# A change to a kernel

A Trainium2 kernel in raw Bass. Each change is traced through the code before it is run; then its result is given, and at the end why.

## The inputs

From the reference program:

~~~python
D_MODEL = 1024
BATCH = 1
SEQ = 256
DEPTH = 1
GRID_W = 64
CTX_LEN = 256
RET_HEADS = 8
RET_QK_DIM = 128
RET_V_DIM = 256
RET_QK = RET_HEADS * RET_QK_DIM
RET_V = RET_HEADS * RET_V_DIM
RET_CHUNK = 128
ROPE_BASE = 10000.0
CONV_DIM = D_MODEL
CONV_WIDTH = 31
N_BRANCHES = 2
N_GROUPS = 4
EXPERTS_PER_GROUP = 8
N_EXPERTS = N_GROUPS * EXPERTS_PER_GROUP
EXPERT_TOP_K = 2
EXPERT_FF = 512
LN_EPS = 1e-5
ALPHA = (2.0 * DEPTH) ** 0.25
BETA = (8.0 * DEPTH) ** -0.25
Q_OFF = 0
K_OFF = Q_OFF + RET_QK
V_OFF = K_OFF + RET_QK
G_OFF = V_OFF + RET_V
GLU_OFF = G_OFF + RET_V
GATE_OFF = GLU_OFF + 2 * CONV_DIM
IN_COLS = GATE_OFF + N_BRANCHES * D_MODEL
DEPTH_2 = 2
N_MIXERS = 2
RMS_EPS = 1e-6
GMLP_EXPAND = 2
GMLP_WIDTH = GMLP_EXPAND * D_MODEL
GMLP_CHUNK = 128
GMLP_GROUPS = 8
GMLP_GROUP_WIDTH = GMLP_WIDTH // GMLP_GROUPS
HEAD_DIM = 64
HEADS_PER_GROUP = D_MODEL // HEAD_DIM
DILATED_GROUPS = ((128, 1), (512, 4), (2048, 16))
N_DIL_GROUPS = len(DILATED_GROUPS)
def setup_inputs(seed=0):
    out = dict(first_inputs(seed))
    for name, value in second_inputs(seed + 1).items():
        if name != "x":
            out[name + "_2"] = value
    return out
def setup_inputs(seed=0):
    import zlib
    import numpy as np
    out = dict(_drawn_inputs(seed))
    spreads = {}
    factors = {'b_ada': 5.249,
     'b_in': 8.0,
     'conv_dw_b': 8.0,
     'conv_ln_g': 26.051,
     'conv_ln_b': 49.476,
     'b_conv_out': 32.61,
     'b_mix_out': 21.913,
     'b_router_grp': 22.998,
     'b_router_exp': 28.041,
     'a_ln_b_2': 5.443,
     'ret_decay_fwd': 3.601,
     'ret_decay_bwd': 3.572,
     'ln1_b': 2.957,
     'ln2_b': 3.235}
    for name, (base, spread) in spreads.items():
        noise = np.random.default_rng([zlib.crc32(name.encode()), seed]).standard_normal(out[name].shape)
        drawn = base * np.exp(spread * noise) if base else spread * noise
        out[name] = __import__('jax').numpy.asarray(drawn.astype(out[name].dtype))
    for name, factor in factors.items():
        out[name] = (out[name] * factor).astype(out[name].dtype)
    return out
~~~

## The kernel

This version passes the check below. Parts that the changes do not touch are left out, as marked.

~~~python
from contextlib import ExitStack
import numpy as np
import concourse.bass as bass
from concourse import mybir
F32 = mybir.dt.float32
F32R = mybir.dt.float32r
BF16 = mybir.dt.bfloat16
ALU = mybir.AluOpType
ACT = mybir.ActivationFunctionType
AX_X = mybir.AxisListType.X
P = 128
T = 256
NT = T // P
D = 1024
KC = D // P
W = 512
HALF_K = 512
UC = HALF_K // P
H = 8
DK = 128
DV = 256
TAPS = 31
# ... lines 23 to 34 left out
RING = 6
ARENA = 53200 - RING * UC * W
FLAG_AT = 16512
RING_AT = FLAG_AT + 32
ARENA_AT = RING_AT + 4 * RING * UC * W
# ... lines 40 to 80 left out
def build(nc, a, out):
    with ExitStack() as ctx:
        sems = {}
        def S(name):
            if name not in sems:
                sems[name] = ctx.enter_context(nc.semaphore(name))
            return sems[name]
        arena = nc.alloc_sbuf_tensor_at("arena", [P, ARENA], F32, offset=ARENA_AT)
        at = [0]
        def carve(*shape, on=None):
            n = int(np.prod(shape))
            o = at[0] if on is None else on
            if on is None:
                at[0] += n
                assert at[0] <= ARENA, at[0]
            v = arena[:, o:o + n]
            if len(shape) == 2:
                v = v.rearrange("p (a b) -> p a b", a=shape[0])
            if len(shape) == 3:
                v = v.rearrange("p (a b c) -> p a b c", a=shape[0], b=shape[1])
            if len(shape) == 4:
                v = v.rearrange("p (a b c d) -> p a b c d", a=shape[0], b=shape[1], c=shape[2])
            return v, o
        def single_pass(name, *shape, on=None):
            return nc.alloc_sbuf_tensor_at(name, [P] + list(shape), F32R, offset=RING_AT if on is None else ARENA_AT + 4 * on)
        ring = nc.alloc_sbuf_tensor_at("ring", [P, RING, UC, W], F32, offset=RING_AT)
        aux, _ = carve(AUXN, W)
        x, o_x = carve(NT, D)
        XT, o_XT = carve(16, T)
        XT2, o_XT2 = carve(8, T)
        _, o_ml = carve(2048)
        z_pad, o_zp = carve(KC, T + 2 * PAD)
        tmp, o_tmp = carve(6, W)
        qT, o_qT = carve(H, T)
        kT, o_kT = carve(H, T)
        v_lat, o_v = carve(NT, H * DV)
        k_ctx, o_kc = carve(NT, D)
# ... lines 118 to 121 left out
        conv, _ = carve(KC, T, on=o_ml)
        cz, _ = carve(NT, D, on=o_zp)
        z_tok, _ = carve(2, NT, W, on=o_S + 2048)
        roped, _ = carve(2, NT, W, on=o_XT2)
        o_lo, _ = carve(NT, 4 * DV, on=o_kc)
        o_hi, _ = carve(NT, 4 * DV, on=o_XT2)
        sg, _ = carve(NT, H * DV, on=o_vc)
        gates, _ = carve(NT, 2048, on=o_v)
        mod_tail, _ = carve(3072, on=o_S)
        gate_f, _ = carve(D, on=o_kT + D)
        uT, _ = carve(16, T, on=o_v)
        x_ctx, _ = carve(NT, D, on=o_vc)
        rows16 = arena[0:32, o_tmp:o_tmp + P]
        bias_raw, _ = carve(W, on=o_tmp + 2048)
        bias_cols, _ = carve(36, on=o_tmp + 512)
        b_cols, _ = carve(2 * KC, on=o_tmp + 560)
# ... lines 138 to 179 left out
        flag = nc.alloc_sbuf_tensor_at("flag", [1, 1], mybir.dt.int32, offset=FLAG_AT)
        ps = ctx.enter_context(nc.psum_tensor("ps", [P, 8, W], F32))
        def pair(p):
            return ps[:, 2 * p:2 * p + 2, :]
# ... lines 184 to 189 left out
        def stream(name, w, cols, nk):
            first[name] = len(units)
            for t, c in enumerate(cols):
# ... lines 193 to 290 left out
        for tt in range(NT):
# ... lines 292 to 321 left out
        for tt in range(NT):
# ... lines 323 to 358 left out
        free0 = o_XT2 + 2048
        b_qT, _ = carve(2, KC, T, on=o_XT)
        b_kT, _ = carve(2, KC, T, on=free0)
        b_v, _ = carve(NT, D, on=free0 + 4096)
        b_acc, _ = carve(DIL, NT, HEADS, HD, on=free0 + 6144)
        b_z, _ = carve(NT, D, on=free0 + 12288)
        b_p, _ = carve(4, 384, on=free0 + 14336)
        b_pT, _ = carve(2, 4, 384, on=free0 + 15872)
        b_t2, _ = carve(NT, W, on=free0 + 18944)
        b_rope, _ = carve(2, NT, W, on=free0 + 19968)
        b_nm, _ = carve(DIL, NT, HEADS, on=o_sm)
        b_s, _ = carve(DIL, NT, HEADS, on=o_sm + 96)
        b_e, _ = carve(DIL, NT, HEADS, on=o_sm + 192)
        b_q, _ = carve(NT, HEADS, on=o_sm + 288)
        a_v, _ = carve(NT, 2048, on=free0)
        a_u, _ = carve(NT, 2048, on=free0 + 4096)
        a_z, _ = carve(NT, 2048, on=free0 + 8192)
        a_ws, _ = carve(KC, P, on=free0 + 12288)
        a_wsT, _ = carve(KC, P, on=free0 + 13312)
        a_tri, _ = carve(P, on=free0 + 14336)
        a_bs, _ = carve(KC, on=free0 + 14336 + P)
        a_bsr = arena[0:KC, free0 + 14600:free0 + 14600 + P]
        y2, _ = carve(NT, D, on=free0 + 6144)
        xt2_hi = single_pass("xt2_hi", KC, T, on=o_XT2)
        xt2_lo = single_pass("xt2_lo", KC, T, on=free0 + 22016)
        yt_hi = single_pass("yt_hi", 16, T, on=o_XT)
        yt_lo = single_pass("yt_lo", 16, T, on=free0)
        ot_hi = single_pass("ot_hi", KC, T, on=o_XT)
        ot_lo = single_pass("ot_lo", KC, T, on=o_XT + KC * T)
        w_hi2 = [single_pass("w_hi2_%d" % i, UC, W, on=(RING2 + i - RING) * UC * W) for i in range(2)]
        w_hi2.append(single_pass("w_hi2_2", UC, W, on=free0 + 24064))
        w_hi_ahead = [single_pass("w_hi_ahead%d" % i, UC, W, on=on) for i, on in enumerate((o_kc, o_vc))]
        ln2_g, _ = carve(D, on=o_XT + 2048)
        ln2_b, _ = carve(D, on=o_XT + 3072)
        pre0, _ = carve(D, on=o_XT2)
        gain0, _ = carve(D, on=o_bias - 512)
        bias0, _ = carve(D, on=o_cn)
        x_pre1, _ = carve(NT, D, on=o_kc)
        gain1, _ = carve(2, W, on=o_vc)
        h1, _ = carve(NT, D, on=o_vc + 2048)
        squares, _ = carve(4, NT)
        row_scale, _ = carve(2, NT)
        w_lo2 = single_pass("w_lo2", RING2, UC, W)
        ut_lo = [single_pass("ut_lo_lat", KC, T, on=o_x), single_pass("ut_lo_ctx", KC, T, on=o_cn)]
        bias_parts = single_pass("bias_parts", W, on=o_bias)
        bias_lead = single_pass("bias_lead", W, on=o_tmp + 2560)
        hot = single_pass("hot", 32, on=o_la)
        rt_lo = single_pass("rt_lo", 16, T, on=o_qT)
        cv_lo = single_pass("cv_lo", KC, T, on=o_tmp)
        o_log = o_cn + 2 * NT * T
        s_cols = [carve(KC, 2, 16, on=o_kT)[0], carve(KC, 2, 16, on=o_log)[0]]
# ... lines 410 to 416 stand in the diff
        weighted, _ = carve(T, on=free0 + 5700)
        hT, _ = carve(FF // P, SLOTS, on=free0 + 7424)
        gate_act, _ = carve(FF // P, SLOTS, on=free0 + 7936)
        gate_up_out, _ = carve(FF, on=free0 + 8192)
        ye_hi = single_pass("ye_hi", W, on=free0 + 9216)
        ye_lo = single_pass("ye_lo", W, on=free0 + 9728)
        ye, _ = carve(W, on=free0 + 9216)
        extra = [carve(UC, W, on=on)[0] for on in (o_S + 2048, o_S, o_XT2, o_XT + 2048)]
# ... lines 425 to 433 stand in the diff
        before_b = nc.alloc_sbuf_tensor_at("before_b", [P, P], BF16, offset=ARENA_AT + 4 * (free0 + 5960))
        hits_b = nc.alloc_sbuf_tensor_at("hits_b", [P, NT, NE], BF16, offset=ARENA_AT + 4 * (free0 + 6032))
        ones_b = nc.alloc_sbuf_tensor_at("ones_b", [P, P], BF16, offset=ARENA_AT + 4 * (free0 + 4736))
        spare, _ = carve(2)
        iota, _ = carve(T, on=free0 + 4352)
        before, _ = carve(P, on=free0 + 4608)
        slot_of, _ = carve(NT, NE, on=free0 + 4928)
        most, _ = carve(2, on=free0 + 4992)
        flag_f = arena[0:1, free0 + 5000:free0 + 5001]
        comb, _ = carve(NT, NE, on=free0 + 6144)
        rt, o_rt = carve(1024, on=free0 + 6300)
        h_tok, _ = carve(NT, D, on=free0 + 8192)
        assert free0 + 8192 + 2048 <= o_v + 4096
        norm_eps = [LN_EPS] * (H // 2) + [LN_EPS, LN_EPS, LN_EPS, RMS_EPS, LN_EPS, RMS_EPS, RMS_EPS, RMS_EPS]
        def suffix(rd):
            return "_b" if rd else ""
        def done_base(rd):
            return PER_ROUND * (rd - 1) if rd else n_before
        def full_of(s_, rd):
            return S("w_full%d%s" % (s_, suffix(rd) if s_ < RING2 else ""))
        def filled_times(s_, rd):
            return NE // 2 * (rd - 1) if rd and s_ < RING2 else fills_before[s_] + NE // 2 * rd
        def weights(odd, k, second=False):
            if second and not odd and k < EXTRA:
                return extra[k]
            s_ = expert_slot(odd, k)
            return ring[:, s_] if s_ < RING else homes[s_ - RING]
        MOE_NORM = H // 2 + 2
        block = ctx.enter_context(nc.Block())
        @block.sync
        def _(sp):
# ... lines 465 to 469 left out
            sp.dma_start(rows16[16:32], a["b_ada"][0:1, 0:2 * D].rearrange("o (k p) -> (o k) p", p=P)).then_inc(S("load_rows"), 16)
# ... lines 471 to 478 left out
            for part in range(2):
                for name, b in (("in", a["b_in"]), ("tail", a["b_ada"][0:1, 2 * D:6 * D]), ("conv", a["b_conv_out"]), ("mix", a["b_mix_out"])):
                    r = 32 * part + BIAS_ROWS[name]
# ... lines 482 to 511 left out
                ahead = [at_unit["tail", 1, 0], at_unit["tail", 1, 1], at_unit["tail", 2, 0]]
                if n in ahead:
                    sp.wait_ge(S("retT_turned"), 4)
                    expert_unit(0, 1, ahead.index(n), 0)
                if n == at_unit["tail", 6, 0]:
                    sp.wait_ge(S("merged"), 2)
                    for k in (4, 5):
                        expert_unit(0, 1, k, 0)
                if n == n_before - 1:
                    sp.wait_ge(S("unit_done"), end_of("conv", 1))
                    sp.wait_ge(S("mT_turned"), 2)
                    sp.dma_start(iota, a["c_iota"]).then_inc(S("load_slots"), 16)
                    sp.dma_start(before, a["c_before"]).then_inc(S("load_slots"), 16)
                if n == 3:
                    sp.dma_start(x, a["x"][0].rearrange("(t p) c -> p t c", p=P)).then_inc(S("load_x"), 16)
                if n == 5:
                    sp.dma_start(x_ctx, a["ctx"][0].rearrange("(t p) c -> p t c", p=P)).then_inc(S("load_ctx"), 16)
                if n == at_unit["glu", 1, 0]:
                    for name, v in zip(names[0:2], views[0:2]):
                        sp.dma_start(v, a[name]).then_inc(S("load_rope"), 16)
                    sp.dma_start(wr[:, :, 0:NG], a["w_router_grp"][0].rearrange("(p k) g -> p k g", p=P)).then_inc(S("load_router"), 16)
                    sp.dma_start(wr[:, :, NG:36], a["w_router_exp"][0].rearrange("(p k) g -> p k g", p=P)).then_inc(S("load_router"), 16)
                    sp.dma_start(br[:, 0:NG], a["b_router_grp"].broadcast_to([P, NG])).then_inc(S("load_router"), 16)
                    sp.dma_start(br[:, NG:36], a["b_router_exp"].broadcast_to([P, NE])).then_inc(S("load_router"), 16)
            def next_pair(e, rd):
                for odd in range(2):
                    for k in range(6):
                        sp.wait_ge(S("unit_done" + suffix(rd)), e * 6 + (done_base(rd) - 12 + 6 * odd + k + 1))
                        expert_unit(e, odd, k, rd)
            def second_pair():
                sp.wait_ge(S("h_ready"), NT)
                for k in range(2):
# ... lines 544 to 550 stand in the diff
                    expert_unit(4 if k < EXTRA else 2, 0, k, 0)
                for k in range(6):
                    sp.wait_ge(S("unit_done"), n_before + 6 + k + 1)
                    expert_unit(2, 1, k, 0)
            def third_pair():
                for odd in range(2):
                    for k in range(0 if odd else EXTRA, 6):
                        sp.wait_ge(S("unit_done"), n_before + 12 + 6 * odd + k + 1)
                        expert_unit(4, odd, k, 0)
            def first_pair():
                sp.wait_ge(S("unit_done"), end_of("mix", 1))
                for k in range(2):
                    expert_unit(0, 0, k, 0)
                expert_unit(0, 1, 3, 0)
                for k in range(2, 6):
                    sp.wait_ge(S("unit_done"), max(n for n in range(n_before) if slots_of[n] == expert_slot(0, k)) + 1)
                    expert_unit(0, 0, k, 0)
            def stream_round(rd):
                if rd == 0:
                    first_pair()
                else:
                    if rd == 1:
                        sp.wait_ge(S("unit_done"), n_before + n_moe)
                    else:
                        sp.wait_ge(S("unit_done_b"), done_base(rd))
                    for odd in range(2):
                        for k in range(6):
                            expert_unit(0, odd, k, rd)
                if rd:
                    next_pair(2, rd)
                    next_pair(4, rd)
                else:
                    second_pair()
                    third_pair()
                    for v, name in ((ln2_g, "ln2_g"), (ln2_b, "ln2_b"), (pre0, "norm_pre_2")):
                        sp.dma_start(v, a[name][0:1].broadcast_to([P, D])).then_inc(S("load_gains"), 16)
# ... lines 587 to 622 left out
        def _(pe):
# ... lines 624 to 631 left out
            def gemm_unit(name, t, j, hi, lo, nk=2, bias=None, at=0, half=None):
# ... lines 633 to 645 left out
                for tt in range(NT):
# ... lines 647 to 650 left out
                    if half is not None and j == nk - 1 and tt == 0:
                        mm.then_inc(S(half), 1)
                mm.then_inc(S("unit_done"), 1)
            def gemm_parts(name, t, key, hi, lo, nk=2, half=None):
                for j in range(nk):
                    gemm_unit(name, t, j, hi, lo, nk, half=half)
# ... lines 657 to 942 left out
            def turn_h(tt):
                pe.wait_ge(S("h_ready"), tt + 1)
                o = claim(("eT", tt))
                for k in range(KC):
                    mm = pe.transpose(o[:, k // 4, P * (k % 4):P * (k % 4 + 1)], h_moe[:, tt, P * k:P * (k + 1)], ident)
# ... lines 948 to 954 left out
            def turn_logits():
# ... lines 956 to 959 left out
                mm.then_inc(S("logits_turned"), 1)
# ... lines 961 to 976 left out
            def most_filled():
                pe.wait_ge(S("most_ready"), 1)
                claim("most")
                pe.transpose(ps[0:1, 2 * plan["most"][0], 0:P], most[:, 0:1], ident).then_inc(S("most_turned"), 1)
# ... lines 981 to 983 left out
                s_ = expert_slot(odd, k)
                if order == "second" and not odd and k < EXTRA:
                    pe.wait_ge(S("extra_full%d" % (k // 2)), 32)
                else:
                    missed = s_ in EVEN_SLOTS[:EXTRA] and order != "first" and not (rd and s_ < RING2)
                    pe.wait_ge(full_of(s_, rd), e * 8 + 16 * (filled_times(s_, rd) + 1 - missed))
            def gate_up_product(e, odd, rd, order):
                if not odd:
                    for half in range(2):
                        pe.wait_ge(S("x_half%d" % half), e + NE * rd + 2)
                for j in range(2):
                    for k in (2 * j, 2 * j + 1):
                        arrived(e, odd, k, rd, order)
                    for c in range(UC):
                        for i in range(2):
                            for q in range(2):
                                x_ = x_pair[:, UC * j + c, SLOTS * odd + 32 * q:SLOTS * odd + 32 * (q + 1)]
                                mm = pe.matmul(ps[SLOTS * i + 32 * q:SLOTS * i + 32 * (q + 1), 0, :], x_, weights(odd, 2 * j + i, order == "second")[:, c, :],
                                               start=(j == 0 and c == 0), stop=(j == 1 and c == UC - 1))
                            if c == UC - 1:
                                mm.then_inc(S("unit_done" + suffix(rd)), 1)
            def down_product(e, odd, rd, order):
                for j in range(2):
                    arrived(e, odd, 4 + j, rd, order)
                    for r in range(2):
                        for half in range(2):
                            for q in range(2):
                                mm = pe.matmul(ps[SLOTS * half + 32 * q:SLOTS * half + 32 * (q + 1), 3, :], hT[:, 2 * j + r, 32 * q:32 * (q + 1)],
                                               weights(odd, 4 + j)[:, 2 * r + half, :], start=(j == 0 and r == 0), stop=(j == 1 and r == 1))
                    mm.then_inc(S("unit_done" + suffix(rd)), 1)
            def gather(e, half, rd):
# ... lines 1015 to 1024 stand in the diff
                    for part in (ye_hi, ye_lo):
                        for j in range(2):
                            s_ = slice(SLOTS * j, SLOTS * (j + 1))
                            mm = pe.matmul(y[tt][:, j, :], selT[s_, P * tt:P * (tt + 1)], part[s_, :],
                                           start=(begin and part is ye_hi), stop=False, skip_group_check=True)
                mm.then_inc(S("scattered"), 1)
            def scatter_whole(rd):
                pe.wait_ge(S("ye_whole"), rd + 1)
                for tt in range(NT):
                    for j in range(2):
                        s_ = slice(SLOTS * j, SLOTS * (j + 1))
                        mm = pe.matmul(y[tt][:, j, :], selT[s_, P * tt:P * (tt + 1)].bitcast(F32), ye[s_, :],
                                       start=False, stop=False, skip_group_check=True)
                mm.then_inc(S("scattered"), 1)
            def expert(e, odd, rd, order="later", head=False, begin=False, tail=False):
                gi = e + (odd + NE * rd)
                gate_up_product(e, odd, rd, order)
                if not head:
                    pe.wait_ge(S("ye_hi"), e + (odd + (NE - 1) * rd))
                    pe.wait_ge(S("ye_lo"), e + (odd + (NE - 1) * rd))
                    scatter(begin)
                pe.wait_ge(S("selw_ready"), gi + 1)
                for tt in range(NT):
                    mm = pe.transpose(ps[:, 3, P * tt:P * (tt + 1)], selw[:, tt].rearrange("p a s -> p (a s)"), ident)
                mm.then_inc(S("sel_turned"), 1)
                pe.wait_ge(S("gate_up_left"), gi + 1)
                for c in range(FF // P):
                    mm = pe.transpose(ps[:, 1, P * c:P * (c + 1)], gate_up_out[:, P * c:P * (c + 1)], ident)
                mm.then_inc(S("gate_up_turned"), 1)
                if not tail:
                    gather(e + 2, odd, rd)
                pe.wait_ge(S("selT"), gi + 1)
                pe.wait_ge(S("slot_weight"), gi + 1)
                pe.wait_ge(S("hT_ready"), gi + 1)
                down_product(e, odd, rd, order)
            def experts(rd):
                gather(0, 0, rd)
                gather(0, 1, rd)
                if rd == 0:
                    most_filled()
                order = "later" if rd else "first"
                expert(0, 0, rd, order, head=True)
                expert(0, 1, rd, order, begin=(rd == 0))
                for odd in range(2):
                    expert(2, odd, rd, "later" if rd else "second")
                with pe.Fori(4, NE - 3, 2) as e:
                    for odd in range(2):
                        expert(e, odd, rd)
# ... lines 1073 to 1079 stand in the diff
            pe.wait_ge(S("flag_set"), 1)
            more = pe.value_load(flag[0:1, 0:1], min_val=0, max_val=1)
            with pe.If(more > 0):
                for rd in range(1, ROUNDS):
                    experts(rd)
                pe.wait_ge(S("hi_restored"), AHEAD)
            first_tile("a", "aT", h_tok, "a_in_ready")
            for t in range(1, 8):
                gemm_parts("a", t, ("a", t), xt2_hi, xt2_lo)
            pe.wait_ge(S("load_gmlp"), 64)
            for c in range(2):
                o = claim(("wsT", c))
                for j in range(4):
                    mm = pe.transpose(o[:, 0, P * j:P * (j + 1)], a_ws[:, 4 * c + j, :], ident)
                if c == 1:
                    mm = pe.transpose(o[:, 1, 0:KC], a_bsr, ident[0:KC, 0:KC])
                mm.then_inc(S("wsT_turned"), 1)
            pe.wait_ge(S("wsT_ready"), 2)
            pe.wait_ge(S("v_normed"), 1)
            for i in range(4):
                o = claim(("sv", i))
                for tt in range(NT):
                    for g in (2 * i, 2 * i + 1):
                        mm = pe.matmul(o[:, tt, 256 * (g % 2):256 * (g % 2 + 1)], a_wsT[:, g, :],
                                       a_v[:, tt, 256 * g:256 * (g + 1)], start=True, stop=True)
                mm.then_inc(S("sv_done"), 1)
            def turn_y(c):
                pe.wait_ge(S("y_gated"), c + 1)
                turn(("yT", c), lambda tt, j: a_z[:, tt, W * c + P * j:W * c + P * (j + 1)], "yT_turned")
            gemm_parts("a", 8, ("a", 8), xt2_hi, xt2_lo)
            for t in range(9, 12):
                gemm_parts("a", t, ("a", t), xt2_hi, xt2_lo)
# ... lines 1112 to 1117 left out
            gemm_parts("a_out", 1, ("a_out", 1), yt_hi, yt_lo, nk=4, half="y_half")
# ... lines 1119 to 1178 left out
            gemm_unit("b_out", 1, 1, ot_hi, ot_lo, half="y_half")
        @block.vector
        def _(dve):
# ... lines 1182 to 1218 left out
            def norm_gain_bias(v, g, b, chunks, begin=0):
                for c in range(begin, chunks):
                    cols = slice(W * c, W * (c + 1))
                    row = row_ready(dve, (g, c))
                    for tt in range(NT):
                        link(dve.scalar_tensor_tensor(v[:, tt, cols], v[:, tt, cols], mv[:, tt, 0:1], row, ALU.subtract, ALU.mult))
# ... lines 1225 to 1263 left out
            link(dve.tensor_tensor(lg, lg, la[:, 2, :], ALU.subtract))
# ... lines 1265 to 1273 left out
            def rest_part(name, c, hi, lo, key=None, f=None):
                dve.wait_ge(S("part_lead"), lead_no(name, c))
                def part(v, f):
# ... lines 1277 to 1279 left out
                freed(dve.tensor_tensor(part(lo, 4 * c if f is None else f), src, part(hi, 4 * c).bitcast(F32), ALU.subtract), key)
            def own_remainder(n):
                m, w = part_of(n)
                dve.wait_ge(S("w_hi_full"), m + 1)
                dve.tensor_tensor(w_lo2[:, slots_of[n]], ring[:, slots_of[n]], w[:, :, :].bitcast(F32), ALU.subtract).then_inc(S("w_lo_vector"), 1)
# ... lines 1285 to 1310 left out
            def u_rest(s, c):
                dve.wait_ge(S("u_hi"), 2 * s + c + 1)
                f = KC * s + 4 * c
                dve.tensor_tensor(ut_lo[s][:, 4 * c:4 * c + 4, :], uT[:, f:f + 4, :], yt_hi[:, f:f + 4, :].bitcast(F32), ALU.subtract).then_inc(S("u_split"), 1)
# ... lines 1315 to 1347 left out
            def conv_taps(n):
                for m in range(taps_done[0], min(taps_done[0] + n, TAPS * KC)):
                    half, j = m // (4 * TAPS), m % (4 * TAPS) // 4
                    k = 4 * half + m % 4
                    if m % (4 * TAPS) == 0:
                        pair_evacuated(dve, ("zT", half))
                        if half == 0:
# ... lines 1355 to 1464 left out
            def head_norm(i):
# ... lines 1466 to 1469 left out
                for h in (2 * i, 2 * i + 1):
                    for tt in range(NT):
                        link(dve.tensor_scalar(dst[:, tt, DV * (h % 4):DV * (h % 4 + 1)], o[:, h % 2, DV * tt:DV * (tt + 1)],
                                               head_mv[:, h % 2, tt, 0:1], head_rstd[:, h % 2, tt:tt + 1], ALU.subtract, ALU.mult))
                settle()
                free_pair(("av", i))
            def gate_heads(half):
                dve.wait_ge(S("silu_g"), 2 * half + 2)
                v = sg[:, :, D * half:D * (half + 1)]
                dve.tensor_tensor(v, v, (o_lo, o_hi)[half], ALU.mult).then_inc(S("ret_ready"), 1)
# ... lines 1480 to 1520 left out
            def rest_ret(c):
                dve.wait_ge(S("part_lead"), lead_no("retT", c))
                f = (KC + 4 * c) % (2 * KC)
                freed(dve.tensor_tensor(rt_lo[:, f:f + 4, :].rearrange("p k (t n) -> p t k n", t=NT), buf(("retT", c)).rearrange("p t (k n) -> p t k n", k=4),
                                        yt_hi[:, f:f + 4, :].bitcast(F32).rearrange("p k (t n) -> p t k n", t=NT), ALU.subtract), ("retT", c))
# ... lines 1526 to 1557 left out
            def merge(t):
# ... lines 1559 to 1561 left out
                freed(dve.tensor_tensor(v, gates[:, :, D + W * t:D + W * (t + 1)], buf(("conv", t)), ALU.mult), ("conv", t))
# ... lines 1563 to 1594 left out
            ln1_g, ln1_b = gain_rows("ln1_g"), gain_rows("ln1_b")
            link(dve.tensor_tensor(two(gain_h), ln1_g, two(gt[:, 2 * D:3 * D]), ALU.mult))
            link(dve.tensor_tensor(two(bias_rows), ln1_b, two(gt[:, 2 * D:3 * D]), ALU.mult))
            settle()
            def by_rows(v):
                return v.rearrange("p (q k) -> p q k", k=KC)
            def by_blocks(v):
                return v.rearrange("p (k q) -> p q k", k=KC)
            link(dve.tensor_tensor(by_blocks(bias_h), by_rows(bias_rows), by_rows(gt[:, D:2 * D]), ALU.add))
            lo_of("mix", 1, 1)
            def add_mixed(t, tt):
                cols = slice(W * t, W * (t + 1))
                v = h_moe[:, tt, cols]
                pair_evacuated(dve, ("tail", t))
                ins = dve.tensor_tensor(v, buf(("mix", t))[:, tt, :], gt[:, cols], ALU.mult)
                if tt == 1:
                    freed(ins, ("mix", t))
                    pair_evacuated(dve, ("mix", t))
                else:
                    link(ins)
                    settle()
                link(dve.scalar_tensor_tensor(x[:, tt, cols], x[:, tt, cols], ALPHA, v, ALU.mult, ALU.add))
                settle()
                link(dve.bn_stats(stats[:, tt, t, :], x[:, tt, cols]))
            def ln1_asked(tt):
                settle()
                link(dve.bn_aggr(mv[:, tt, :], stats[:, tt, 0:2, :]))
                settle()
                dve.tensor_scalar(ms[:, tt:tt + 1], mv[:, tt, 1:2], LN_EPS, None, ALU.add).then_inc(S("power_asked"), 1)
            def expert_input(tt):
                v = h_moe[:, tt, :]
                link(dve.scalar_tensor_tensor(by_blocks(v), by_rows(x[:, tt, :]), mv[:, tt, 0:1], by_rows(gain_h), ALU.subtract, ALU.mult))
# ... lines 1627 to 1638 stand in the diff
                add_mixed(0, tt)
            dve.wait_ge(S("unit_done"), end_of("mix", 1))
            add_mixed(1, 0)
            ln1_asked(0)
            expert_input(0)
# ... lines 1644 to 1662 stand in the diff
            def rb(*shape):
                v, _ = carve(*shape, on=oo[0])
                oo[0] += int(np.prod(shape))
                return v
            g_max, g_e, g_sum, g_hit, g_first = rb(NT), rb(NT, NG), rb(NT), rb(NT, NG), rb(NT)
            pick, l8, m1, hit1, hit2, m2, e2, wsum, w1, w2 = rb(NT, NG, NEG), rb(NT, NEG), rb(NT), rb(NT, NEG), rb(NT, NEG), rb(NT), rb(NT), rb(NT), rb(NT), rb(NT)
            l8b, c8, m8 = rb(NT, NEG), rb(NT, NEG), rb(NT, NEG)
            def one(ins):
                link(ins)
                settle()
            def wide(v, n):
                return v.unsqueeze(2).broadcast_to([P, NT, n])
            def first_max(hit, src, mx, n):
                one(dve.tensor_reduce(mx, src, AX_X, ALU.max))
                one(dve.tensor_tensor(hit, src, wide(mx, n), ALU.is_equal))
                one(dve.tensor_tensor(hit, hit, rank[:, 0:n].unsqueeze(1).broadcast_to([P, NT, n]), ALU.mult))
                one(dve.tensor_reduce(g_first, hit, AX_X, ALU.max))
                one(dve.tensor_tensor(hit, hit, wide(g_first, n), ALU.is_equal))
            gl = lgt[:, :, 0:NG]
            first_max(g_hit, gl, g_max, NG)
            dve.tensor_tensor(g_e, gl, wide(g_max, NG), ALU.subtract).then_inc(S("router_exp"), 1)
            el = lgt[:, :, NG:36].rearrange("p t (g e) -> p t g e", g=NG)
            for tt in range(NT):
                link(dve.tensor_tensor(pick[:, tt], el[:, tt], g_hit[:, tt].unsqueeze(2).broadcast_to([P, NG, NEG]), ALU.mult))
            settle()
            for tt in range(NT):
                link(dve.tensor_reduce(l8[:, tt], pick[:, tt].rearrange("p g e -> p e g"), AX_X, ALU.add))
            settle()
            first_max(hit1, l8, m1, NEG)
            one(dve.tensor_scalar(l8b, hit1, -3.0e38, None, ALU.mult))
            one(dve.tensor_tensor(l8b, l8b, l8, ALU.add))
            first_max(hit2, l8b, m2, NEG)
            dve.tensor_tensor(e2, m2, m1, ALU.subtract).then_inc(S("router_exp"), 1)
# ... lines 1696 to 1725 left out
            def overfull():
                dve.wait_ge(S("most_turned"), 1)
                dve.tensor_reduce(flag_f, ps[0:1, 2 * plan["most"][0], 0:P], AX_X, ALU.max).then_inc(S("pair_free%d" % plan["most"][0]), 1)
                pair_evacuated(dve, "most")
                dve.tensor_scalar(flag[0:1, 0:1], flag_f, float(SLOTS), None, ALU.is_ge).then_inc(S("flag_set"), 1)
            def norm_residual():
                for tt in range(NT):
                    v = two(x[:, tt, :])
                    link(dve.scalar_tensor_tensor(v, v, mv[:, tt, 0:1], ln1_g, ALU.subtract, ALU.mult))
# ... lines 1735 to 1741 left out
            def select(e, rd):
                for odd in range(2):
                    for tt in range(NT):
                        ins = dve.tensor_scalar(sel[:, tt, SLOTS * odd:SLOTS * (odd + 1)], slots_from(rd), slot_of[:, tt, bass.ds(e + odd, 1)], None, ALU.is_equal)
# ... lines 1746 to 1751 left out
            def second_half(e, rd):
                dve.wait_ge(S("gathered"), e + NE * rd + 2)
                dve.tensor_copy(x_pair[:, UC:KC, :].rearrange("p k s -> p (k s)"), ps[:, 0, :]).then_inc(S("x_half1"), 2)
            def expert(e, odd, rd, head=False, tail=False):
                gi = e + (odd + NE * rd)
                if not head:
                    dve.wait_ge(S("ye_hi"), e + (odd + (NE - 1) * rd))
                    dve.scalar_tensor_tensor(ye_lo[:, :], ps[:, 3, :], slot_weight[:, 0:1], ye_hi[:, :].bitcast(F32),
                                             ALU.mult, ALU.subtract).then_inc(S("ye_lo"), 1)
# ... lines 1761 to 1764 left out
                dve.tensor_scalar(selT[:, :], ps[:, 3, 0:T], 0.0, None, ALU.is_gt).then_inc(S("selT"), 1)
                dve.wait_ge(S("gate_act"), gi + 1)
                dve.tensor_tensor(hT[:, :, :], ps[:, 1, :].rearrange("p (c g s) -> p c g s", c=FF // P, g=2)[:, :, 1, :], gate_act, ALU.mult).then_inc(S("hT_ready"), 1)
# ... lines 1768 to 1816 left out
            def mixer_input(tt):
                link(dve.scalar_tensor_tensor(h_tok[:, tt, :], x[:, tt, :], mv[:, tt, 0:1], gain0, ALU.subtract, ALU.mult))
# ... lines 1819 to 1821 left out
            def rest_tokens(name, tt):
                dve.wait_ge(S("part_lead"), lead_no(name, tt))
                x_ = slice(P * tt, P * (tt + 1))
                freed(dve.tensor_tensor(xt2_lo[:, :, x_].rearrange("p (c k) n -> p c k n", c=2), buf((name, tt)).rearrange("p c (k n) -> p c k n", k=4),
                                        xt2_hi[:, :, x_].bitcast(F32).rearrange("p (c k) n -> p c k n", c=2), ALU.subtract), (name, tt))
            def norm_x(tt):
                link(dve.scalar_tensor_tensor(x[:, tt, :], x[:, tt, :], mv[:, tt, 0:1], ln2_g, ALU.subtract, ALU.mult))
# ... lines 1829 to 1899 left out
            def normed_product(tt, dst, key, gain):
                link(dve.scalar_tensor_tensor(dst[:, tt, 0:W], y2[:, tt, 0:W], rstd[:, tt:tt + 1], gain[:, 0, :], ALU.mult, ALU.mult))
                return dve.scalar_tensor_tensor(dst[:, tt, W:D], buf(key)[:, tt, :], rstd[:, tt:tt + 1], gain[:, 1, :], ALU.mult, ALU.mult)
# ... lines 1903 to 1937 left out
            def join_ahead(c):
# ... lines 1939 to 1944 left out
                for g in range(DIL):
                    ins = dve.tensor_tensor(heads_of(b_e[:, g], c), q, heads_of(b_nm[:, g], c), ALU.subtract)
# ... lines 1947 to 2052 left out
        def _(pool):
# ... lines 2054 to 2066 left out
            def remainders_to(end):
                for n in by_pool:
# ... lines 2069 to 2072 left out
                    for k in range(UC):
                        ins = pool.tensor_tensor(w_lo2[:, slots_of[n], k, :], ring[:, slots_of[n], k, :], w[:, k, :].bitcast(F32), ALU.subtract)
# ... lines 2075 to 2118 left out
        def _(act):
            def evacuate(key, dst, view=None, func=ACT.Copy):
# ... lines 2121 to 2136 left out
            def leading_part(n):
                act.wait_ge(S("w_full%d" % slots_of[n]), 16 * fills[n])
                act.activation(part_of(n)[1][:, :, :], ring[:, slots_of[n]], ACT.Copy).then_inc(S("w_hi_full"), 1)
            def lead_part(name, c, dst, key=None):
                act.wait_ge(S(name + "_turned"), c + 1)
                act.activation(chunks(dst, c), four(buf(key or (name, c))), ACT.Copy).then_inc(S("part_lead"), 1)
# ... lines 2143 to 2148 left out
            def product_rows(name, t, i):
# ... lines 2150 to 2154 left out
                act.activation(mod_rows[name != "ada"][:, i % 2, :], buf((name, t))[:, 0, :], ACT.Copy).then_inc(S("mod_rows"), 1)
            act.wait_ge(S("rows_turned"), 1)
            act.activation(sT, buf("turn_rows")[:, 0, 0:16], ACT.Silu).then_inc(S("silu_c"), 1)
            act.activation(b_cols, buf("turn_rows")[:, 0, 16:32], ACT.Copy).then_inc(S("b_cols"), 1)
            act.activation(cwT, buf("turn_rows")[:, 1, 0:256].rearrange("p (k n) -> p k n", k=KC), ACT.Copy).then_inc(S("pair_free%d" % plan["turn_rows"][0]), 1)
# ... lines 2160 to 2166 left out
            def lead_u(n):
                act.wait_ge(S("u_ready"), n + 1)
                act.activation(yt_hi[:, 4 * n:4 * n + 4, :], uT[:, 4 * n:4 * n + 4, :], ACT.Copy).then_inc(S("u_hi"), 1)
# ... lines 2170 to 2202 left out
            def decay_keys(h):
# ... lines 2204 to 2208 left out
                for tt in range(NT):
                    for d in range(2):
                        ins = act.activation(kd[:, tt, d, :], k_ctx[:, tt, DK * h:DK * (h + 1)], ACT.Copy, scale=wdec[:, d, tt, h:h + 1])
# ... lines 2212 to 2311 left out
            def lead_ret(c):
                act.wait_ge(S("retT_turned"), c + 1)
                f = (KC + 4 * c) % (2 * KC)
                act.activation(yt_hi[:, f:f + 4, :].rearrange("p k (t n) -> p t k n", t=NT), four(buf(("retT", c))), ACT.Copy).then_inc(S("part_lead"), 1)
# ... lines 2316 to 2332 left out
            lead("ret", 0, 2)
            product_rows("tail", 0, 4)
            lead("ret", 0, 3)
            spread(0)
            lead("ret", 1, 0)
            product_rows("tail", 1, 5)
            act.wait_ge(S("cz_normed"), 1)
            act.activation(cz, cz, ACT.Silu).then_inc(S("cz_ready"), 1)
            lead("ret", 1, 1)
            spread(1)
            lead("ret", 1, 2)
            product_rows("tail", 2, 6)
            spread(2)
            lead("ret", 1, 3)
            product_rows("tail", 3, 7)
            lead("conv", 0, 0)
            spread(3)
            for c in range(2):
                lead_part("cvT", c, xt2_hi)
            lead("conv", 0, 1)
            lead("conv", 1, 0)
            product_rows("tail", 4, 8)
            lead("conv", 1, 1)
            spread(4)
            lead_part("mT", 0, ot_hi)
            lead("mix", 0, 0)
            product_rows("tail", 5, 9)
            lead_part("mT", 1, ot_hi)
            spread(5)
            lead("mix", 1, 0)
            lead("mix", 0, 1)
            lead("mix", 1, 1)
# ... lines 2365 to 2388 stand in the diff
            act.activation(spare[:, 0:1], minus_half[:, 0:1], ACT.Exp)
            act.wait_ge(S("router_exp"), 1)
            g_e, _ = carve(NT, NG, on=o_rt + NT)
            e2, _ = carve(NT, on=o_rt + NT + NT * NG + NT + NT * NG + NT + NT * NG * NEG + NT * NEG + NT + 2 * NT * NEG + NT)
            act.activation(g_e, g_e, ACT.Exp).then_inc(S("router_exped"), 1)
            act.wait_ge(S("router_exp"), 2)
            act.activation(e2, e2, ACT.Exp).then_inc(S("router_exped"), 1)
            act.activation(spare[:, 1:2], minus_half[:, 0:1], ACT.Silu)
            def first_half(e, rd):
                act.wait_ge(S("gathered"), e + NE * rd + 1)
                act.activation(x_pair[:, 0:UC, :].rearrange("p k s -> p (k s)"), ps[:, 2, :], ACT.Copy).then_inc(S("x_half0"), 2)
            def rows_by_pair(v):
                return v.rearrange("p (j r q) -> p j q r", j=2, r=2)
            def pairs_of(v):
                return v.rearrange("p (j q r) -> p j q r", j=2, r=2)
            def output_whole(rd):
                act.wait_ge(S("unit_done" + suffix(rd)), 6 * NE + done_base(rd))
                act.activation(ye, ps[:, 3, :], ACT.Copy, scale=slot_weight[:, 0:1]).then_inc(S("ye_whole"), 1)
            def hi_ahead(i, again):
                n = first["a"] + i
                k = slots_of[n]
                if again:
                    act.wait_ge(S("w_full%d_b" % k), 16 * (NE // 2 * (ROUNDS - 1) + 1))
                else:
                    act.wait_ge(S("w_full%d" % k), 16 * fills[n])
                act.activation(part_of(n)[1][:, :, :], ring[:, k], ACT.Copy).then_inc(S("hi_restored" if again else "w_hi_full"), 1)
            def expert(e, odd, rd, head=False):
                gi = e + (odd + NE * rd)
                done = e * 6 + (6 * odd + done_base(rd))
                if not head:
                    act.wait_ge(S("unit_done" + suffix(rd)), done)
                    act.activation(ye_hi[:, :], ps[:, 3, :], ACT.Copy, scale=slot_weight[:, 0:1]).then_inc(S("ye_hi"), 1)
                act.wait_ge(S("unit_done" + suffix(rd)), done + 4)
                act.activation(rows_by_pair(gate_up_out), pairs_of(ps[:, 0, :]), ACT.Copy).then_inc(S("gate_up_left"), 1)
                act.wait_ge(S("sel_turned"), gi + 1)
                act.activation(weighted, ps[:, 3, 0:T], ACT.Copy, accum_out=slot_weight[:, 0:1]).then_inc(S("slot_weight"), 1)
                act.wait_ge(S("gate_up_turned"), gi + 1)
                act.activation(gate_act, ps[:, 1, :].rearrange("p (c g s) -> p c g s", c=FF // P, g=2)[:, :, 0, :], ACT.Silu).then_inc(S("gate_act"), 1)
# ... lines 2427 to 2451 left out
            def lead_tokens(name, tt):
                act.wait_ge(S(name + "_turned"), tt + 1)
                act.activation(xt2_hi[:, :, P * tt:P * (tt + 1)].rearrange("p (c k) n -> p c k n", c=2),
                               buf((name, tt)).rearrange("p c (k n) -> p c k n", k=4), ACT.Copy).then_inc(S("part_lead"), 1)
            def square(junk, src, i, tt):
                act.activation(junk, src, ACT.Square, scale=D ** -0.5, accum_out=squares[:, i, tt:tt + 1]).then_inc(S("squared"), 1)
# ... lines 2458 to 2461 left out
            def first_product(key, nk):
                act.wait_ge(S("unit_done"), end_of(key[0], key[1], nk))
                freed(act.activation(y2[:, :, 0:W], buf(key), ACT.Copy), key)
                pair_evacuated(act, key)
                for tt in range(NT):
                    square(y2[:, tt, W:D], y2[:, tt, 0:W], 1, tt)
            def last_product(key, nk, half):
                act.wait_ge(S("squared"), 6 * half - 2)
                for tt in range(NT):
                    if tt == 0:
                        act.wait_ge(S("y_half"), half)
                    else:
                        act.wait_ge(S("unit_done"), end_of(key[0], key[1], nk))
                    square(y2[:, tt, W:D], buf(key)[:, tt, :], 2, tt)
# ... lines 2476 to 2502 left out
            for t in range(20):
                g = BGROUP[t]
                leading_to(end_of("b", t) - 1)
                if BKIND[t] in "vz":
                    act.wait_ge(S("unit_done"), end_of("b", t))
                    if BKIND[t] == "v":
# ... lines 2509 to 2511 left out
                        scaled(dst, ("b", t), 1, ACT.Copy)
# ... lines 2513 to 2519 left out
                for what, g, c in slots[t]:
                    if what == "turn":
                        n = 4 * g + c
                        for i in range(2):
# ... lines 2524 to 2526 left out
                            freed(act.activation(b_pT[:, c % 2, 2 * i:2 * i + 2, :], buf(("turn", g, c, i))[:, :, 0:384], ACT.Copy), ("turn", g, c, i))
# ... lines 2528 to 2548 left out
def bias_columns():
    out = np.zeros((P, 36), np.float32)
    r = np.arange(32)
    for part in range(2):
        out[32 * part + r, r] = 1
        out[32 * part + r, 32] = 1 - 2 * part
        out[32 * part + r, 33] = part
        out[32 * part + BIAS_ROWS["tail"] + 4:32 * part + BIAS_ROWS["tail"] + 6, 34] = 1
# ... lines 2557 to 2596 left out
def kernel(**inputs):
# ... lines 2598 to 2606 left out
    out = nc.dram_tensor("out_0", (1, T, D), F32, kind="ExternalOutput").ap()
# ... lines 2608 to 2610 left out
~~~

## The check

Each version is built for the chip and then run in the instruction-level simulator with its race detector on. The run must end, and the outputs must be finite and agree with the reference within bounds. A version can fail by a data race, a semaphore race, a deadlock, NaN or inf, wrong values, a read of memory that it has not written, or a refusal by the build. The simulator fills memory that was never written with NaN and refuses most reads of bytes that still belong to an earlier tile. The race detector takes semaphore waits and drains, with what follows from them, as order. Queue order serves between TensorE's matmuls and transposes, except in the row-tile case below; on another engine it does not order a compute instruction's write after an earlier compute instruction's read, whatever the distance. It also counts as data races, when nothing orders them, two engines on one PSUM bank and 32-partition quadrant, reads included; two matmuls from different row tiles of one tiling mode into one bank and quadrant; and two Pool instructions in which different Q7 cores both read or both write the same 16 partitions, the cores being counted from each operand's start partition. A wait on an engine's compute instruction covers its earlier compute instructions. Most reads of SBUF or PSUM bytes last written under another tensor's name are refused, padding included.

## Change 1, to the kernel above

~~~diff
--- before.py
+++ after.py
@@ -410,7 +410,7 @@
         pick = [carve(2, P, on=o_kT + 1024)[0], carve(2, P, on=o_log + 256)[0]]
         mod_rows = [carve(2, W, on=o_qT)[0], carve(2, W, on=o_tmp + 2048)[0]]
         x_pair, _ = carve(KC, P, on=free0 + 3072)
-        sel = nc.alloc_sbuf_tensor_at("sel", [P, NT, P], BF16, offset=ARENA_AT + 4 * (free0 + 4096))
+        sel, _ = carve(NT, P, on=free0 + 4096)
         selw, _ = carve(NT, 2, SLOTS, on=free0 + 5120)
         selT = single_pass("selT", T, on=free0 + 5376)
         slot_weight, _ = carve(2, on=free0 + 5696)
@@ -425,9 +425,7 @@
         logits_T, _ = carve(NT, P, on=free0 + 3072)
         homes = [carve(UC, W, on=on)[0] for on in (o_kc, o_vc, o_vc + 2048, o_XT, o_v, o_v + 2048)]
         assert o_kc == o_v + 4096 and o_vc == o_kc + 2048 and o_vc + 4096 == o_S
-        h_parts = [nc.alloc_sbuf_tensor_at("h_part%d" % i, [P, NT, D], BF16, offset=ARENA_AT + 4 * (free0 + 1024 * i)) for i in range(3)]
-        h_rest, _ = carve(NT, D, on=o_XT + 2048)
-        h_moe, _ = carve(NT, D, on=o_qT)
+        h_moe, _ = carve(NT, D, on=free0)
         gain_h, _ = carve(D, on=o_cn)
         bias_h, _ = carve(D, on=o_kT)
         bias_rows, _ = carve(D, on=o_kT + D)
@@ -544,7 +542,6 @@
                     extra_unit(k)
                 sp.wait_ge(S("routed"), NT)
                 extra_unit(2)
-                sp.wait_ge(S("h_left"), 4)
                 extra_unit(3)
                 for k in range(6):
                     sp.wait_ge(S("unit_done"), n_before + k + 1)
@@ -1015,10 +1012,9 @@
                 pe.wait_ge(S("sel_ready"), e + NE * rd + 2)
                 for k in range(UC * half, UC * (half + 1)):
                     o_ = P * (k % UC)
-                    for i, part in enumerate(h_parts):
-                        for tt in range(NT):
-                            mm = pe.matmul(ps[:, 0 if half else 2, o_:o_ + P], part[:, tt, P * k:P * (k + 1)], sel[:, tt, :],
-                                           start=(i == 0 and tt == 0), stop=(i == 2 and tt == NT - 1))
+                    for tt in range(NT):
+                        mm = pe.matmul(ps[:, 0 if half else 2, o_:o_ + P], h_moe[:, tt, P * k:P * (k + 1)], sel[:, tt, :],
+                                       start=(tt == 0), stop=(tt == NT - 1))
                 mm.then_inc(S("gathered"), 1)
             def scatter(begin):
                 for tt in range(NT):
@@ -1073,7 +1069,6 @@
                 for odd in range(2):
                     expert(NE - 2, odd, rd, tail=True)
                 scatter_whole(rd)
-            pe.wait_ge(S("h_left"), 4)
             pe.wait_ge(S("pair_free0"), entry0)
             pe.wait_ge(S("pair_free1"), entry1)
             experts(0)
@@ -1627,12 +1622,6 @@
                 settle()
                 power_ready()
                 dve.scalar_tensor_tensor(v, v, rstd[:, tt:tt + 1], bias_h, ALU.mult, ALU.add).then_inc(S("h_ready"), 1)
-            def h_first_rest(tt):
-                dve.wait_ge(S("h_part"), tt + 1)
-                dve.tensor_tensor(h_rest[:, tt, :], h_moe[:, tt, :], h_parts[0][:, tt, :], ALU.subtract).then_inc(S("h_left"), 1)
-            def h_second_rest(tt):
-                dve.wait_ge(S("h_part"), NT + tt + 1)
-                dve.tensor_tensor(h_parts[2][:, tt, :], h_rest[:, tt, :], h_parts[1][:, tt, :], ALU.subtract).then_inc(S("h_left"), 1)
             dve.wait_ge(S("load_x"), 32)
             dve.wait_ge(S("unit_done"), end_of("mix", 0))
             for tt in range(NT):
@@ -1644,19 +1633,15 @@
             add_mixed(1, 1)
             ln1_asked(1)
             expert_input(1)
-            h_first_rest(0)
             dve.wait_ge(S("load_slots"), 32)
             link(dve.tensor_copy(before_b[:, :], before))
             link(dve.memset(ones_b[:, :], 1.0))
-            h_first_rest(1)
-            h_second_rest(0)
-            h_second_rest(1)
             dve.wait_ge(S("load_router"), 64)
             dve.wait_ge(S("load_rope"), 32)
             rank_at = o_rt + 512
             rank, _ = carve(NEG, on=rank_at)
+            dve.wait_ge(S("logits_turned"), 1)
             link(dve.tensor_scalar(rank, row_fb[:, 1, 0:NEG], -(T - NEG - 1.0), None, ALU.add))
-            dve.wait_ge(S("logits_turned"), 1)
             freed(dve.tensor_tensor(lgt, buf("router")[:, :, 2 * P:2 * P + 36], br.unsqueeze(1).broadcast_to([P, NT, 36]), ALU.add), "router")
             pair_evacuated(dve, "router")
             oo = [o_rt]
@@ -2365,24 +2350,16 @@
             act.wait_ge(S("merged"), 2)
             product_rows("tail", 6, 10)
             spread(6)
-            def h_lead(tt):
-                act.wait_ge(S("h_ready"), tt + 1)
-                act.activation(h_parts[0][:, tt, :], h_moe[:, tt, :], ACT.Copy).then_inc(S("h_part"), 1)
             def evacuate_h(tt):
                 act.wait_ge(S("eT_turned"), tt + 1)
                 evacuate(("eT", tt), XT2[:, :, P * tt:P * (tt + 1)].rearrange("p (c k) n -> p c k n", c=2), lambda p_: p_.rearrange("p c (k n) -> p c k n", k=4))
             def logits_left(tt):
                 act.wait_ge(S("routed"), tt + 1)
                 act.activation(logits_T[0:36, tt, :], buf("router")[0:36, tt, 0:P], ACT.Copy).then_inc(S("logits_left"), 1)
-            h_lead(0)
             evacuate_h(0)
             logits_left(0)
             product_rows("tail", 7, 11)
-            h_lead(1)
             evacuate_h(1)
-            for tt in range(NT):
-                act.wait_ge(S("h_left"), tt + 1)
-                act.activation(h_parts[1][:, tt, :], h_rest[:, tt, :], ACT.Copy).then_inc(S("h_part"), 1)
             logits_left(1)
             spread(7)
             act.wait_ge(S("half_set"), 1)
~~~

### Trace

1. The hunks, in the diff's order.
 - `sel` changes from its own BF16 tensor to an F32 carve at `free0 + 4096`.
 - `h_parts` and `h_rest` go, and `h_moe` moves from `o_qT` to `free0`.
 - SP drops `wait_ge(S("h_left"), 4)` before `extra_unit(3)`.
 - `gather` becomes two F32 matmuls per `k` instead of six BF16 ones, in banks 0 and 2.
 - PE drops its `h_left` wait before `experts(0)`.
 - DVE loses `h_first_rest` and `h_second_rest`, with their calls.
 - On DVE, `logits_turned` is awaited before `rank` is written instead of after.
 - ACT loses `h_lead` and the `h_parts[1]` copies.

2. Layout of `sel`. `NT*P` = 256 words, so it runs from free0+4096 to +4352. `iota` begins at +4352, so the two touch without overlap. `x_pair` is `KC*P` = 1024 words from +3072 and ends at +4096. The old BF16 tensor ended at +4224, so +4224..+4352 is new ground.
 Who used those bytes? `o_XT2` is followed by 2048 words, so `free0` equals `o_ml`. `o_zp` is therefore free0+2048. `z_pad` has 8*286 = 2288 words if PAD is 15, as 31 taps suggest, which puts `o_tmp` at free0+4336. The new bytes hold the end of `z_pad` and the first 16 words of `tmp`, where `cv_lo` also sits. `cv_lo` is read by the conv product, which is long finished when DVE has passed `end_of("mix", 1)`. `select` runs after routing, so these bytes are free. This closes.

3. Layout of `h_moe`. `NT*D` = 2048 words, free0 to +2048, which is exactly the `o_ml` region that `conv` held. `logits_T` and `x_pair` begin at +3072. Of the expert buffers, `hT` is at +7424, `gate_up_out` at +8192 and `ye_hi` at +9216.
 The old place, `o_qT` = free0+7408, overlapped `hT` and `gate_act`. That was tolerable only because `h_moe` was dead once it had been split. Every gather now reads `h_moe`, so the move is necessary, and free0 is clear of those buffers. `extra[2]` is at `o_XT2` with 2048 words and ends at free0. `homes` start at `o_kc`, `o_vc`, `o_XT` and `o_v`; the assertion `free0 + 8192 + 2048 <= o_v + 4096` and the carve order keep them outside this range. The old `h_parts` occupied free0 to +3072 throughout the experts, which agrees with the range being unused there.

4. Is the first write to the new `h_moe` too early? `add_mixed(0, tt)` writes it after `dve.wait_ge(S("unit_done"), end_of("mix", 0))`, earlier than the old `h_lead(0)`. The visible former tenant is `conv`. Its contents become `cz`, then `cvT`, the conv product, the merge, `mT`, and the operand of `mix`. The mix 0 product needs both `mT` chunks, so its `unit_done` follows every PE read in that chain, and the ACT and DVE steps before it too. DVE's own earlier accesses to `conv` are ordered by the same chain of semaphores, not by queue order. Other aliases of `o_ml` might stand in left-out lines; none is visible. This closes on the printed text.

5. Do the gathers have their data? DVE's last write is `dve.scalar_tensor_tensor(v, v, ...).then_inc(S("h_ready"), 1)`. PE's `turn_h(tt)` waits `h_ready >= tt + 1`, so after `turn_h(1)` both token tiles are complete for PE. `gather` also waits `sel_ready >= e + NE*rd + 2`: 2 at e=0, 18 at e=16, 32 at e=30 in round 0. The `h_left` wait protected only the parts, which no longer exist. All these bytes are written and read through `arena`, so no foreign name is read.

6. Gather arithmetic. For half 0, k is 0 to 3 and columns are 0, 128, 256, 384 of bank 2; half 1 has k 4 to 7 in bank 0. Each group is tt=0 with `start` and tt=1 with `stop`. The next group's start clears the bank's bits but not its data, by the Trainium skill's PSUM page, and the earlier group is already closed, so nothing is lost. Operands are both F32, 128x128 each, with 128 output columns. F32 operands also appear in the `a_wsT` product. The three parts summed to `h_moe`; the direct F32 product selects the same rows with ones and zeros. `expert_input` stores through `by_blocks`, and the parts kept that column order, so the slice `P*k` means the same channels. Values hold.

7. `sel` as F32. DVE writes it with `is_equal`, and the gather pairs it with an F32 `h_moe`, so no dtype is mixed. `selw` is also F32; the lines that write it are left out.

8. `extra_unit(3)` writes `o_XT + 2048`. The removed wait guarded reads of `h_rest` there. The remaining tenant is `ot_lo`, read by mix. SP has waited `h_ready >= NT`, which follows DVE's wait on `end_of("mix", 1)`, so those reads are complete.

9. Does removing DVE's waits on `h_part` expose a write? Before `rank` only `before_b` (free0+5960..6024) and `ones_b` (+4736..4800) are written. Both lie in `cv_lo`'s 2048 words (+4336..6384), dead after conv. `rank` is at `o_rt + 512` = free0+6812, inside `mod_rows[1]`, half 0 (+6384..6896). The last printed user of that half is `product_rows("tail", 6, 10)`. Formerly the `h_part` waits put DVE behind ACT's `spread(6)`.
 Is that order lost? `dve.wait_ge(S("logits_turned"), 1)` now precedes `rank`. Turning the logits needs `logits_left`, which ACT issues after `spread(6)`, and `logits_left(1)` comes after `product_rows("tail", 7, 11)` as well. The PE waits inside `turn_logits` are left out, but PE must await that ACT copy. So the moved wait supplies the lost order. `rank` is settled by the first `one(...)` before `first_max` multiplies by it.

10. ACT after the removals. `evacuate_h(tt)` waits `eT_turned`, itself behind `h_ready`; `spread(7)` stays behind `evacuate_h(1)`, so it still follows `h_ready` 2. Writing XT2 follows the conv product's reads of `xt2_hi`.

11. Semaphores and deadlock. `h_part` and `h_left` lose all printed increments and waits together. The moved `logits_turned` wait needs PE and ACT, and neither needs `rank`. PSUM pair counts do not change, because the removed instructions raised no `pair_free` semaphore.

12. After the experts, `a_v` and others overwrite free0. Those writes depend on later PE products, which follow the last gather, as they did for `h_parts`.

13. No fault remains. The riskiest access is the earlier write of `h_moe` over `conv`, closed by `dve.wait_ge(S("unit_done"), end_of("mix", 0))`; next is `rank` over `mod_rows`, closed by the moved wait. The forecast is a pass, with some doubt left for unseen aliases.

Verdict before the run: it passes the check (chance of passing: 88 in 100).

### Result

The version passed the check. It also gave the right result on a Trainium2 chip.

## Why change 1 passed

A near version failed with a data race:

~~~text
RaceCondition: Single-core race (core 0)
WRITE(arena_49) without proper synchronization with prior op READ(arena_49) which is PE instruction #2095, but this WRITE is only synchronized with PE instructions through #2081.
Prior Instruction I-3477 :  PE Matmult out=[dt.float32@ps_set+2560:[[4096, 128], [1, 512]]] in=[dt.float32@arena_49_set+16624:[[40912, 128], [1, 512]], dt.float32@arena_49_set+37360:[[40912, 128], [1, 128]]] start_tensor_calc=False stop_tensor_calc=True tile_size=(128, 128) tile_position=(0, 0)  update:S[mod_spread]++1
[cut]
~~~

From that version to this one:

~~~diff
--- before.py
+++ after.py
@@ -1641,6 +1641,6 @@
             rank_at = o_rt + 512
             rank, _ = carve(NEG, on=rank_at)
+            dve.wait_ge(S("logits_turned"), 1)
             link(dve.tensor_scalar(rank, row_fb[:, 1, 0:NEG], -(T - NEG - 1.0), None, ALU.add))
-            dve.wait_ge(S("logits_turned"), 1)
             freed(dve.tensor_tensor(lgt, buf("router")[:, :, 2 * P:2 * P + 36], br.unsqueeze(1).broadcast_to([P, NT, 36]), ALU.add), "router")
             pair_evacuated(dve, "router")
~~~

The riskiest place is `rank`, written into the bytes of `mod_rows[1]`. It starts at `o_rt + 512`, that is `free0 + 6812`. The message's PE instruction #2095 (I-3477, `S[mod_spread]++1`) reads 512 words from arena word 16624. If PAD is 15 and AUXN is 4 (both left out), `free0` is 10240, and that is `free0 + 6384` to `free0 + 6896`, half 0 of `mod_rows[1]`, and `rank` begins at 17052 inside it.

In the kernel before the change, DVE waited in `h_first_rest` and `h_second_rest` for `h_part`, which ACT raised after `spread(6)`. That likely kept the write behind the matmul. Change 1 removes those waits.

The near version writes `rank` before `dve.wait_ge(S("logits_turned"), 1)`, synchronized with PE only through #2081, so the write races with #2095. The message does not name the writing instruction; it is `rank`, since the move that cured the race changes the order of that write alone. The passing version waits first. `logits_turned` is raised by PE, and the check states that a wait on an engine's compute instruction covers its earlier compute instructions, which orders the write behind #2095. The PE lines that place #2095 before that increment are left out; the pass bears that order out. That rule, from the check's text, decides the case.

The trace in hindsight. Step 9 decided it: it found `rank` inside `mod_rows[1]`, saw that the `h_part` waits had supplied the order, and closed it with the moved `logits_turned` wait. Its offsets +6384 and +6896 fit the message's read if PAD is 15 and AUXN is 4; the message does not print the write's offset.

Step 8 has a false phrase: "The remaining tenant is `ot_lo`". `XT` and `yt_hi` each span 4096 words from `o_XT`, so they cover `o_XT + 2048` too; the printed earlier uses of `yt_hi` precede the mix product, likely harmlessly.

Steps 2, 4, 7, 9 and 10 leaned on left-out lines: PAD, unseen aliases of `o_ml`, the lines for `selw`, the body of `turn_logits`, and the reads of `xt2_hi`. The simulator pass settles the aliases for its detector; the chip run gave the right result.

To carry over. When a change removes copies together with their semaphore waits, check every later write on that engine into reused bytes for an order that those waits supplied incidentally, and find the remaining wait that covers the last reader.
